# A change to a kernel

A Trainium2 kernel in raw Bass. Each change is traced through the code before it is run; then its result is given, and at the end why.

## The inputs

From the reference program:

~~~python
D_MODEL = 1024
BATCH = 1
SEQ = 1024
DEPTH = 1
CHUNK = 64
N_MIXERS = 3
N_HEADS = 16
HEAD_DIM = D_MODEL // N_HEADS
Q_BLOCK = 128
SG_CHUNK = 128
SG_WIDTH = D_MODEL
SG_GROUPS = 8
SG_GROUP_DIM = SG_WIDTH // SG_GROUPS
CONV_WIDTH = 31
D_FF = 4 * D_MODEL
N_A = (DEPTH + 2) // N_MIXERS
N_B = (DEPTH + 1) // N_MIXERS
N_C = DEPTH // N_MIXERS
EPS = 1e-6
D_MIX = D_MODEL
D_POOL = D_MIX // 4
POOL_WINDOWS = (2, 4, 8, 16)
N_POOL_GROUPS = len(POOL_WINDOWS)
POOL_GROUP = D_POOL // N_POOL_GROUPS
D_RWKV = D_MIX - D_POOL
HEAD_SIZE = 64
N_RWKV_HEADS = D_RWKV // HEAD_SIZE
D_DECAY_LORA = 64
D_AAA_LORA = 64
D_GATE_LORA = 128
D_RWKV_IN = 3 * D_RWKV + D_DECAY_LORA + D_AAA_LORA + D_GATE_LORA
D_IN = D_POOL + D_RWKV_IN
N_GROUPS = 4
EXPERTS_PER_GROUP = 8
N_EXPERTS = N_GROUPS * EXPERTS_PER_GROUP
TOP_K = 2
D_EXPERT = D_MODEL // 4
ROW_BLOCK = 128
LN_EPS = 1e-5
LNX_EPS = 64e-5
DEEPNORM_ALPHA = (2.0 * DEPTH) ** 0.25
DEEPNORM_BETA = (8.0 * DEPTH) ** -0.25
def setup_inputs(seed=0):
    out = dict(first_inputs(seed))
    for name, value in second_inputs(seed + 1).items():
        if name != "x":
            out[name + "_2"] = value
    return out
def setup_inputs(seed=0):
    import zlib
    import numpy as np
    out = dict(_drawn_inputs(seed))
    spreads = {}
    factors = {'norm_mix': 4.219,
     'fox_q_norm': 5.695,
     'fox_k_norm': 6.257,
     'a0_2': 4.622,
     'k_k_2': 23.644,
     'k_a_2': 3.193,
     'lnx_b_2': 28.92,
     'ln1_b_2': 3.768,
     'router_group_b_2': 4.998,
     'router_expert_b_2': 7.635,
     'ln2_b_2': 5.52,
     'w_up_2': 4.148,
     'lnx_g_2': 3.401}
    for name, (base, spread) in spreads.items():
        noise = np.random.default_rng([zlib.crc32(name.encode()), seed]).standard_normal(out[name].shape)
        drawn = base * np.exp(spread * noise) if base else spread * noise
        out[name] = __import__('jax').numpy.asarray(drawn.astype(out[name].dtype))
    for name, factor in factors.items():
        out[name] = (out[name] * factor).astype(out[name].dtype)
    return out
~~~

## The kernel

This version passes the check below. Parts that the changes do not touch are left out, as marked.

~~~python
from contextlib import ExitStack
import concourse.bass as bass
from concourse import mybir
F32 = mybir.dt.float32
BF16 = mybir.dt.bfloat16
I32 = mybir.dt.int32
U32 = mybir.dt.uint32
ALU = mybir.AluOpType
ACT = mybir.ActivationFunctionType
AX = mybir.AxisListType
P = 128
S = 1024
D = 1024
# ... lines 14 to 16 left out
HEADS = 16
# ... lines 18 to 32 left out
    def ps(self, name, shape, dt=F32):
        return self.stack.enter_context(self.nc.psum_tensor(f"{self.tag}_{name}", shape, dt))
    def sem(self, name):
        handle = self.stack.enter_context(self.nc.semaphore(f"{self.tag}_{name}"))
        USED.append(handle)
        return handle
# ... lines 39 to 53 left out
    ident = scope.sb("ident", [P, P])
# ... lines 55 to 57 left out
        cleared = c.sem("cleared")
# ... lines 59 to 73 left out
        last = nc.tensor.matmul(pmod[:, m:m + 1], lhsT=acc[m // KT][:, (m % KT) * P:(m % KT + 1) * P],
                                rhs=ones[:, 0:1], start=True, stop=True)
# ... lines 76 to 80 left out
    shift, scale = turned_rows(bank)
    bias, norm = KT, 7 * KT
# ... lines 83 to 91 left out
    bias, norm = KT + 3 * n * KT, KT + (6 + n) * KT
# ... lines 93 to 99 left out
def stage_norm_qkv(nc, x, cols1, w_ada, w_f, b_f, w_qkv, qk_gain, main, xres, modc, cols, silu, hT, wf, fb, ss, f_rows, gates, norm, gain, ident):
# ... lines 101 to 111 left out
    BLOCKS_OF = {"c11": (0, 0), "c22": (1, 1), "c21": (1, 0), "c12": (0, 1)}
# ... lines 113 to 117 left out
        ps = s.ps("ps", [P, 8, NB])
# ... lines 119 to 551 left out
        turn = s.ps("turn", [P, 2, NB])
# ... lines 553 to 837 left out
QB = NB // 2
def finish_pass(nc, dve, C, gate, xres, t1, ended, base, copied):
# ... lines 840 to 845 left out
    def row(c, t, n, from_step):
        cs = slice(n * NB, (n + 1) * NB)
        dve.wait_ge(ended, from_step)
        scaled = step(nc.vector.tensor_tensor(c, c, gate[:, cs], ALU.mult))
# ... lines 850 to 879 left out
def stage_out_mlp(nc, main, tail, early, w1, w2, w_head, xres, ada_acc, b_ada, cols, modc, gates, ones, ident):
# ... lines 881 to 885 left out
    with Scope(nc, "mlp") as s:
# ... lines 887 to 891 left out
        ps = s.ps("ps", [P, 8, NB])
# ... lines 893 to 957 left out
        def bank(n, name):
            extra = 0 if n < 2 else min(2 * (n - 1), 8)
            return (7 * n + PRODUCTS.index(name) + extra) % 8
# ... lines 961 to 987 left out
        with nc.Block() as block:
# ... lines 989 to 1253 left out
            def _(dve):
# ... lines 1255 to 1309 left out
                def down_sums(g, j, i, x):
# ... lines 1311 to 1330 left out
                    else:
                        t1, t2 = ((2 * (g % 2) + e) * P for e in range(2))
# ... lines 1333 to 1463 left out
PAIRS = 6
HS = 64
NPAR = 10
MU_R, MU_K, MU_V, W0, A0, K_K, K_A, R_K, LNX_G, LNX_B = range(NPAR)
WIN = 64
WPAIRS = S // P // 2
LEVELS = 6
# ... lines 1471 to 1474 left out
class Steps:
    def __init__(self, sem, names):
        self.sem, self.names = sem, names.split()
    def at(self, i, name):
        return i * len(self.names) + self.names.index(name) + 1
class Early:
    def __init__(self, scope, par_all):
        self.par_all = par_all
# ... lines 1483 to 1488 left out
def stage_pool(nc, main, tail, early, head_cols, pool_w, inv_count, lora_in, gate, xres, y_dram, ident, pre, A):
    PAD = 16
    LORA, POOLED = (3, 2), (1, 0)
    GROUP_ORDER = LORA + POOLED
    with Scope(nc, "pool") as s:
# ... lines 1494 to 1497 left out
        ps = s.ps("ps", [P, 8, NB])
# ... lines 1499 to 1504 left out
        mixed = main[:, 0:2, 0:D]
        c_in, blank_ready, blanked, pre_in = s.sem("c_in"), s.sem("blank_ready"), s.sem("blanked"), s.sem("pre_in")
        mm, copied, cleared, ended = s.sem("mm"), s.sem("copied"), s.sem("cleared"), s.sem("ended")
# ... lines 1508 to 1511 left out
        with nc.Block() as block:
# ... lines 1513 to 1534 left out
            def _(pe):
                def project(half, n):
                    b = place(half, n)
                    if half and b >= 4:
                        pe.wait_ge(x_taken, KT)
                    at = NB * (1 - half)
                    for k in range(KT):
                        last = nc.tensor.matmul(ps[:, b, :], lhsT=ws[:, n, k, :], rhs=xT[:, k, at:at + NB],
                                                start=(k == 0), stop=(k == KT - 1))
                    last.then_inc(mm, 1)
# ... lines 1545 to 1566 left out
            def _(act):
# ... lines 1568 to 1570 left out
                def scale_pooled(half, n):
                    i = 2 * half + POOLED.index(n)
                    act.wait_ge(pooled, i + 1)
                    nc.scalar.activation(mixed[:, n, half * NB:(half + 1) * NB], ps[:, i, :], ACT.Identity,
                                         scale=hc[:, 2 + n:3 + n]).then_inc(scaled, 1)
# ... lines 1576 to 1595 left out
            def _(dve):
# ... lines 1597 to 1608 left out
                def pool_sums(half, n):
                    hi = PAD + (half + 1) * NB
                    dve.wait_ge(copied, place(half, n) + 1)
                    src, dst, lag, start = z[:, n, :], acc[:, 0, :], 1, PAD + half * (NB - PAD)
                    for level in range(2 + 2 * n):
# ... lines 1614 to 1618 left out
                        else:
                            done(nc.vector.tensor_tensor(dst[:, lo:hi], src[:, lo:hi], src[:, lo - lag:hi - lag], ALU.add))
                            src, dst, lag = dst, acc[:, (level + 1) % 2, :], 2 * lag
# ... lines 1622 to 1643 left out
def stage_rwkv(nc, ps, main, tail, early, pre, w_rkv, lora_up, ln_rows, lora_in, w_mix, ident):
    UT = 2 * P
    UNITS = PAIRS * WPAIRS
    NW = UT // WIN
    HALVES = P // WIN
    MID = WIN // 2 - 1
    TOP = LEVELS - 1
    with Scope(nc, "rwkv") as s:
        ws, up, par_all, gains, cst, head_of, keep = pre.ws, pre.up, pre.par_all, pre.gains, pre.cst, pre.head_of, pre.keep
        xT, mixT = main[:, :, 2 * D:3 * D], main[:, :, 0:D]
# ... lines 1654 to 1659 stand in the diff
        Z = s.sb("Z", [P, 3, UT + 1])
        rkv = s.sb("rkv", [P, 3, UT])
        R, K, V = (rkv[:, n, :] for n in range(3))
        T0, LW, L, LM, SA, AG, RK, KK, SQ, EP, EN, EX = (
            early[:, n * UT:(n + 1) * UT] for n in range(12))
        ends = s.sb("ends", [P, NW + 1])
        fac_log = s.sb("fac_log", [P, NW])
        fac_exp = s.sb("fac_exp", [P, NW])
        fac_in = s.sb("fac_in", [P, NW - 1])
        n2 = s.sb("n2", [P, 2, 2])
        bon = s.sb("bon", [P, 2, 2])
        AR = early[:, 12 * UT:16 * UT].rearrange("p (a b c) -> p a b c", a=2, b=2)
# ... lines 1672 to 1684 left out
        YN = s.sb("YN", [P, 2, 2, HS])
# ... lines 1686 to 1689 left out
        def mixed(u):
            n = min(u, UNITS - 1)
            return mixT[:, 2 + n // WPAIRS, n % WPAIRS * UT:(n % WPAIRS + 1) * UT]
        w_in = [s.sem("w_in_r"), s.sem("w_in_k"), s.sem("w_in_v")]
        mixed_first, rows_in = s.sem("mixed_first"), s.sem("rows_in")
# ... lines 1695 to 1707 stand in the diff
                      "stf0 q st0 stf1 st1 stf2 st2 stf3 st3")
        pool_w = Steps(s.sem("pool_win"), "bv")
        pe_y = Steps(s.sem("pe_norm"), "back")
        act_y = Steps(s.sem("act_norm"), "y_root n0 n1 n2 n3")
        dve_y = Steps(s.sem("dve_norm"), "s0 s1 s2 s3 a0 a1 a2 a3 y_eps y_inv y_nb y_out")
        pool_y = Steps(s.sem("pool_norm"), "y_g y_bv")
        pool_a = Steps(s.sem("pool_make"), "rk")
# ... lines 1715 to 1726 left out
        def wait(eng, steps, unit, name):
            if not (isinstance(unit, int) and unit < 0):
                eng.wait_ge(steps.sem, steps.at(unit, name))
        def each_unit(eng, body, around_last=None):
            for q in range(-1, UNITS + 1):
                last = q % WPAIRS == WPAIRS - 1
                nxt = q + 1 < UNITS
# ... lines 1734 to 1738 left out
        with nc.Block() as block:
# ... lines 1740 to 1756 left out
            def _(pe):
                A_BANK, B_BANK = 6, 7
                def body(q, col, new_pair, prev, win, nxt):
# ... lines 1760 to 1778 left out
                    def project(n, halves):
                        if not nxt:
                            return
                        banks = (A_BANK, 4) if n == 0 else (B_BANK, 1)
                        if 0 in halves:
                            if new_pair:
                                pe.wait_ge(w_in[n], 16 * new_pair)
                            if n == 0:
                                wait(pe, act_a, u, "a")
                            else:
                                wait(pe, act_a, u, "g")
                                if win:
                                    wait(pe, act_w, q, "aw1")
                        for at in halves:
                            k, half = at // 2, at % 2
                            if n and at == 1:
                                wait(pe, dve_a, u, "n2")
                            for m in range(2):
                                last = nc.tensor.matmul(ps[heads(m), banks[half], 0:UT], lhsT=ws[heads(half), n, k, heads(m)],
                                                        rhs=columns(k, heads(half)), start=(k == 0), stop=(k == KT - 1))
                        if 2 * KT - 1 in halves:
                            last.then_inc(pe_a.sem, 1)
                    def gram(w):
                        for n in range(2):
                            at = (2 * w + n) * 2 * WIN
                            for i, h, e in quarters(w):
                                last = nc.tensor.matmul(ps[rows(e), 2 + h, at:at + 2 * WIN].rearrange("p (a b) -> p a b", a=2),
                                                        lhsT=KB[heads(h), w, 1 - n, rows(e)],
                                                        rhs=AR[heads(h), u % 2, :, w * P + e * WIN:w * P + (e + 1) * WIN],
# ... lines 1808 to 1814 stand in the diff
                                                     V[:, w * P:(w + 1) * P])):
                                last = nc.tensor.transpose(ps[:, w, n * P:(n + 1) * P], src, ident[:])
                        last.then_inc(pe_w.sem, 1)
                    if nxt:
# ... lines 1819 to 1822 left out
                        wait(pe, act_a, u - 1, "v")
                        wait(pe, act_w, y, "y1")
                        nc.tensor.matmul(ps[:, B_BANK, UT:2 * UT], lhsT=up[:, 2, :], rhs=lora_in[:, 1, bass.ds(col, UT)],
                                         start=True, stop=True).then_inc(pe_a.sem, 1)
                        project_keys()
                    if win:
# ... lines 1829 to 1833 left out
                        last.then_inc(pe_w.sem, 1)
# ... lines 1835 to 1840 left out
                                                            rhs=factor[heads(h), h:h + 1], start=True, stop=True)
                        return last
                    def between(l):
# ... lines 1844 to 1849 stand in the diff
                                sums_by_head(0, RK, rk_all[:, q, :]).then_inc(pe_w.sem, 1)
# ... lines 1851 to 1874 stand in the diff
                        if l == 2:
                            project(0, range(10, 13))
                        if l == 3:
                            project(2, range(1, 4))
                        if l == 4:
                            project(2, range(8, 11))
                    for l in range(1, LEVELS):
                        if win:
                            wait(pe, dve_w, q, f"ti{l - 1}")
# ... lines 1884 to 1886 left out
                            last.then_inc(pe_w.sem, 1)
                        between(l)
                        if win:
                            wait(pe, act_w, q, f"x{l}")
                            if l == 1:
                                wait(pe, act_w, q, "tx_1")
                            else:
                                wait(pe, dve_w, q, f"tx{l - 1}")
                            if l == TOP and nxt:
                                wait(pe, dve_a, u, "r_z")
                            for i, w, h, e, at in crossed():
                                if l < TOP:
                                    last = nc.tensor.matmul(ps[rows(e), 2 + h, w * WIN:(w + 1) * WIN], lhsT=TX[rows(at), i, :],
                                                            rhs=XS[rows(at), i, :], start=True, stop=True)
                                else:
                                    last = nc.tensor.matmul(ps[rows(at), 4, i * WIN:(i + 1) * WIN], lhsT=XS[rows(at), i, :],
                                                            rhs=TX[rows(at), i, :], start=True, stop=True)
                            last.then_inc(pe_w.sem, 1)
# ... lines 1905 to 1910 stand in the diff
                                last = gram(w)
                            last.then_inc(pe_a.sem, 1)
# ... lines 1913 to 1921 stand in the diff
                            if w == tile:
# ... lines 1923 to 1928 stand in the diff
                        return ps[heads(h), (4 if w == 0 else 0) + e, 0:HS]
                    def y_from_v(w):
                        for i, h, e in quarters(w):
                            nc.tensor.matmul(y_out(h, w, e), lhsT=GM[rows(e), h, w, 3, :], rhs=tm[rows(e), w, 2, heads(h)],
# ... lines 1933 to 1957 left out
                    if nxt:
                        wait(pe, act_a, u, "v")
                    else:
                        wait(pe, act_w, y, "y1")
                    y_from_v(0)
                    wait(pe, act_w, q, "gh0")
                    e_from_v(0)
                    wait(pe, act_w, q, "gh1")
                    for w in range(2):
                        for i, h, e in quarters(w):
                            last = nc.tensor.matmul(ps[heads(h), 2 + e, w * WIN:(w + 1) * WIN], lhsT=GH[rows(e), i, 0, :],
# ... lines 1969 to 1974 stand in the diff
                    for w in range(2):
                        for i, h, e in quarters(w):
                            last = nc.tensor.matmul(ps[heads(h), e, w * HS:(w + 1) * HS], lhsT=GH[rows(e), i, 0, :],
                                                    rhs=tm[rows(e), w, 0, heads(h)], start=True, stop=True)
                    last.then_inc(pe_w.sem, 1)
                    y_from_h(0)
                    e_from_h(0).then_inc(pe_w.sem, 1)
                    wait(pe, act_w, q, "z")
                    wait(pe, dve_w, y, "st3")
                    wait(pe, pe_w, q, "own0")
                    e_state(0)
                    e_from_v(1)
                    e_from_h(1).then_inc(pe_w.sem, 1)
# ... lines 1988 to 2004 left out
                    if nxt:
                        gram(1).then_inc(pe_a.sem, 1)
                    wait(pe, pe_w, q, "own2")
                    y_state(2)
                    y_state(3).then_inc(pe_w.sem, 1)
                def mix_first(n):
                    if n == 0:
                        pe.wait_ge(mix_in, 32)
                        wait(pe, act_w, UNITS - 1, "y1")
                        wait(pe, dve_w, UNITS - 1, "st3")
                        wait(pe, dve_y, (PAIRS - 1) * WPAIRS, "y_out")
# ... lines 2016 to 2022 stand in the diff
            def _(act):
                def body(q, col, new_pair, prev, win, nxt):
                    u, y = q + 1, q - 1
                    def make(*args, **kw):
                        if nxt:
                            nc.scalar.activation(*args, **kw).then_inc(act_a.sem, 1)
                    def copy(steps, dst, src):
# ... lines 2030 to 2035 stand in the diff
                            if l == 1:
                                wait(act, act_w, q, "tx_1")
                            copy(act_w, XS[:].rearrange("p (h w) t -> p h (w t)", h=2), ps[:, 2:4, 0:2 * WIN])
                    if nxt:
                        wait(act, dve_a, u - 1, "fac_in")
# ... lines 2041 to 2043 left out
                    if win:
                        wait(act, pe_w, q, "turn")
# ... lines 2046 to 2050 left out
                        for w in range(2):
                            for h in range(2):
                                nc.scalar.activation(tm[:, w, 0, heads(h)], ps[:, w, P + h * HS:P + (h + 1) * HS], ACT.Identity,
                                                     scale=n2[:, w, h:h + 1]).then_inc(act_w.sem, 1)
                        wait(act, dve_w, q, "tx0")
                        for e in range(2):
                            copy(act_w, TX[rows(1 - e), 2:4, :], XS[rows(e), 2:4, :])
# ... lines 2058 to 2086 stand in the diff
                    if prev:
                        wait(act, dve_y, y, "y_nb")
# ... lines 2089 to 2097 stand in the diff
                        for w in range(2):
# ... lines 2099 to 2111 stand in the diff
                def body(q, col, new_pair, prev, win, nxt):
                    u, y = q + 1, q - 1
                    tt = nc.gpsimd.tensor_tensor
                    if prev:
                        gain = gains[:, (y // WPAIRS) * P:(y // WPAIRS + 1) * P].unsqueeze(1).to_broadcast([P, 2, P])
                        wait(pool, act_y, y, "n3")
                        tt(YN[:].rearrange("p w h d -> p w (h d)"), YN[:].rearrange("p w h d -> p w (h d)"), gain,
                           ALU.mult).then_inc(pool_y.sem, 1)
                        wait(pool, pool_w, y, "bv")
                        wait(pool, pool_y, y, "y_g")
                        tt(YN[:], YN[:], BV[:], ALU.add).then_inc(pool_y.sem, 1)
                        wait(pool, pool_y, y, "y_bv")
# ... lines 2124 to 2133 left out
            def _(dve):
                tt, ts, stt = nc.vector.tensor_tensor, nc.vector.tensor_scalar, nc.vector.scalar_tensor_tensor
# ... lines 2136 to 2143 left out
                def body(q, col, new_pair, prev, win, nxt):
                    u, y = q + 1, q - 1
                    def make(need, ins_of, *args, **kw):
                        if nxt:
                            if need:
                                wait(dve, dve_a, u, need)
                            ins_of(*args, **kw).then_inc(dve_a.sem, 1)
                    def norm(need, ins_of, *args, **kw):
                        if prev:
                            if need:
                                wait(dve, dve_y, y, need)
                            ins_of(*args, **kw).then_inc(dve_y.sem, 1)
# ... lines 2156 to 2160 left out
                    def get(steps, unit, name, exists):
                        if exists:
                            wait(dve, steps, unit, name)
                    def t_in(l):
                        if l < TOP:
                            get(pe_w, q, f"t{l}", win)
                            window(None, put, by_head(TI), block_of[l],
                                   ps[:, 2:4, 0:2 * WIN].rearrange("p h (w t) -> p h w t", w=2))
                            window(f"ti{l}", nc.vector.transpose, tail[:, 256:384], tail[:, 0:128])
                            for e in range(2):
                                window(None, nc.vector.transpose, tail[rows(1 - e), 384:512], tail[rows(e), 128:256])
                        else:
                            get(pe_w, q, f"u{l}", win)
                            window(f"tx{l - 1}", put, by_head(TX), block_of[l],
                                   ps[:, 4, 0:4 * WIN].rearrange("p (h w t) -> p h w t", h=2, w=2))
                    def col_of(n, table=par_all):
                        at = min(u, UNITS - 1) * NPAR + n
                        return table[:, at:at + 1]
# ... lines 2179 to 2204 left out
                    make("lw", nc.vector.tensor_tensor_scan, L[:], keep[:], LW[:], 0.0, ALU.mult, ALU.add)
                    make("scan", tt, windows(LM), windows(L), windows(L)[:, :, MID:MID + 1].to_broadcast([P, NW, WIN]), ALU.subtract)
                    make("lm", tt, EX[:], LM[:], LW[:], ALU.subtract)
                    make("lm", copy, ends[:, 1:NW + 1], windows(LM)[:, :, WIN - 1])
                    make("ends", tt, fac_log[:], ends[:, 0:NW], windows(L)[:, :, MID], ALU.add)
                    make("fac", copy, ends[:, 0:1], ends[:, NW:NW + 1])
                    if new_pair is not None:
# ... lines 2212 to 2261 stand in the diff
                           AR[:, q % 2, 1, :].rearrange("p (w e t) -> p w e t", w=2, e=HALVES), ALU.add)
                    def state_in(n):
                        get(pe_w, q, f"e{n}", win)
                        window(f"stf{n}", stt, out=ST[:, n + 1, :], in0=ps[:, (4, 0)[n // HALVES] + n % HALVES, 0:HS],
                               scalar=fac_in[:, n:n + 1], in1=STF[:], op0=ALU.mult, op1=ALU.add)
# ... lines 2267 to 2273 stand in the diff
                        window("st2", nc.vector.memset, STF[:], 0.0)
                        get(pe_w, q, "e3", win)
                        window(None, nc.vector.memset, ST[:, 0, :], 0.0)
                    else:
                        window("st2", ts, STF[:], ST[:, NW - 1, :], fac_exp[:, 0:1], None, ALU.mult)
# ... lines 2279 to 2282 left out
                    make(None, copy, fac_in[:], fac_exp[:, 1:NW])
                nc.vector.memset(ends[:], 0.0).then_inc(cleared, 1)
                nc.vector.memset(ST[:], 0.0).then_inc(cleared, 1)
                ts(halves, par_all[:], 0.5, None, ALU.mult).then_inc(cleared, 1)
                ts(rest_ka, par_all[:], -0.5, 1.0, ALU.mult, ALU.add).then_inc(cleared, 1)
# ... lines 2288 to 2294 stand in the diff
    for c in range(2):
        done(nc.vector.bn_stats(stats[:, c, :], src[:, c * NB:(c + 1) * NB]))
    done(nc.vector.bn_aggr(mv[:, 0:2], stats[:].rearrange("p a b -> p (a b)")))
    nc.vector.tensor_scalar(mv[:, 2:3], mv[:, 1:2], LN_EPS, None, ALU.add).then_inc(root_ready, 1)
    dve.wait_ge(rooted, n + 1)
    done(nc.vector.reciprocal(mv[:, 2:3], mv[:, 2:3]))
    nc.vector.tensor_scalar(plain, src, mv[:, 0:1], mv[:, 2:3], ALU.subtract, ALU.mult).then_inc(plain_ready, 1)
# ... lines 2302 to 2333 left out
def stage_mix_route(nc, ps, mixT, ws, rows, hres, h_dram, w_router, b_router, counts_in, tok_of_row, routing, w_gu, w_d, gu, dn,
# ... lines 2335 to 2339 left out
    with Scope(nc, "mixr") as s:
# ... lines 2341 to 2354 left out
        both = s.sb("both", [P, TT, EXPERTS])
# ... lines 2356 to 2373 left out
        with nc.Block() as block:
# ... lines 2375 to 2394 left out
            def _(pe):
# ... lines 2396 to 2400 left out
                def turn(t):
# ... lines 2402 to 2503 left out
            def _(dve):
                step = [0]
                tt, ts, stt, red, ttr = (nc.vector.tensor_tensor, nc.vector.tensor_scalar, nc.vector.scalar_tensor_tensor,
# ... lines 2507 to 2601 left out
def stage_experts_combine(nc, h_dram, w_gu, w_d, gu, dn, xg, over, tok_of_row, routing, y_dram, room, more_room, spare, rows, diag, hres,
                          dest, wgt, ln_rows, out_rows, ident):
    NW = 4
# ... lines 2605 to 2624 left out
        ps = s.ps("ps", [P, 2 * RING, NB])
        plist, pg, ph, py = (ps[:, 2 * n:2 * n + 2, :] for n in range(4))
# ... lines 2627 to 2638 left out
        y_out = [s.sem("y_out0"), s.sem("y_out1")]
# ... lines 2640 to 3050 left out
    ident, ones, cumul = consts
# ... lines 3052 to 3056 left out
    norm = scope.sb("norm", [P, TT, 2 * HEADS])
# ... lines 3058 to 3064 left out
    tail = scope.sb("tail", [P, 7 * NB])
# ... lines 3066 to 3071 left out
    ident, ones, cumul = consts
# ... lines 3073 to 3076 left out
            ps = x.ps("ps", [P, 8, NB])
# ... lines 3078 to 3123 left out
    src, dst = a[:, None] % WIN, a[None, :WIN]
# ... lines 3125 to 3169 left out
def kernel(**inputs):
# ... lines 3171 to 3173 left out
    I = {k: np.asarray(v) for k, v in inputs.items()}
    L = {**layouts_first(np, I), **layouts_second(np, I), **layouts_third(np, I)}
    nc = _bacc.Bacc("TRN2", target_bir_lowering=False, num_devices=1)
    arrays, A = {}, {}
# ... lines 3178 to 3180 left out
        A[name] = nc.dram_tensor(f"in_{name}", a.shape, mybir.dt.from_np(a.dtype), kind="ExternalInput").ap()
    out = nc.dram_tensor("out_0", (1, S, D), F32, kind="ExternalOutput").ap()
    h_rows = nc.dram_tensor("h_rows", (S, D), F32, kind="Internal").ap()
    f_rows = nc.dram_tensor("f_rows", (HEADS, S), F32, kind="Internal").ap()
# ... lines 3185 to 3189 left out
        main, tail, early, gates, norm = first_program(nc, A, g, xres, f_rows, consts)
# ... lines 3191 to 3194 left out
~~~

## The check

Each version is built for the chip and then run in the instruction-level simulator with its race detector on. The run must end, and the outputs must be finite and agree with the reference within bounds. A version can fail by a data race, a semaphore race, a deadlock, NaN or inf, wrong values, a read of memory that it has not written, or a refusal by the build. The simulator fills memory that was never written with NaN and refuses most reads of bytes that still belong to an earlier tile.

## Change 1, to the kernel above

~~~diff
--- before.py
+++ after.py
@@ -1654,6 +1654,8 @@
         halves = tail[:, 768:768 + UNITS * NPAR]
         rest_ka = tail[:, 1024:1024 + UNITS * NPAR]
         rk_all = tail[:, 1280:1280 + 2 * UNITS].rearrange("p (u h) -> p u h", h=2)
+        mu_first, mu_count = min(MU_R, MU_K, MU_V), 3
+        rest_mu = tail[:, 1280 + 2 * UNITS:1280 + (2 + mu_count) * UNITS].rearrange("p (u m) -> p u m", m=mu_count)
         causal = cst[:, 0:4, :].rearrange("p a b -> p (a b)")
         level = [cst[:, 4 + n, :] for n in range(LEVELS)]
         same_place = cst[:, 4 + LEVELS, :]
@@ -1695,13 +1697,13 @@
         up_in, cleared, zeroed, mix_in = s.sem("up_in"), s.sem("cleared"), s.sem("zeroed"), s.sem("mix_in")
         pe_l = Steps(s.sem("pe_lora"), "wa")
         pe_a = Steps(s.sem("pe_make"), "g k kk_sum r v gram")
-        act_a = Steps(s.sem("act_make"), "w a k g ag kk_sq kk ep en ex fac r v")
-        dve_a = Steps(s.sem("dve_make"), "lw scan lm lx ends fac ends_on k_d k k_a sq_max n2 "
-                      "r_z r_d r sakk A B K v_z v_d v R carry fac_in")
-        pe_w = Steps(s.sem("pe_win"), "turn ak_v x1 t1 x2 bonus t2 " +
-                     " ".join(f"x{l} t{l}" for l in range(3, TOP)) + f" x{TOP} u{TOP} gh0 gh1 q z own0 "
+        act_a = Steps(s.sem("act_make"), "w a k k_part g ag ep en ex fac kk_sq kk r r_part v v_part")
+        dve_a = Steps(s.sem("dve_make"), "lw scan lm lx ends fac ends_on k sq_max n2 k_a "
+                      "r_z sakk A v_z B K r R v carry fac_in")
+        pe_w = Steps(s.sem("pe_win"), "turn ak_v x1 t1 x2 t2 " +
+                     " ".join(f"x{l}" + " bonus" * (l == 3) + f" t{l}" for l in range(3, TOP)) + f" x{TOP} u{TOP} gh0 gh1 q z own0 "
                      "e0 own1 e1 y_half e2 own2 e3 y")
-        act_w = Steps(s.sem("act_win"), "tmkv aw0 aw0_0 aw0_1 b0 b1 b2 b3 tx_0 tx_1 aw1 " + " ".join(f"x{l}" for l in range(1, LEVELS)) +
+        act_w = Steps(s.sem("act_win"), "tmkv aw0 aw0_0 aw0_1 b0 b1 b2 b3 tx_0 tx_1 x1 aw1 " + " ".join(f"x{l}" for l in range(2, LEVELS)) +
                       " gh0 gh1 z y0 y1")
         dve_w = Steps(s.sem("dve_win"), "gb0 gb1 gb2 gb3 ab0 ab1 tx0_0 tx0 gk ti0_0 ti0 ti1 tx1_0 tx1_1 tx1 ti2 tx2_0 tx2_1 tx2 bon "
                       "ti3 tx3_0 tx3_1 tx3 ti4 tx4_0 tx4_1 tx4 tx5 "
@@ -1808,7 +1810,7 @@
                                                         start=True, stop=True)
                         return last
                     if win:
-                        wait(pe, dve_a, q, "R")
+                        wait(pe, dve_a, q, "v")
                         wait(pe, dve_w, y, "st3")
                         for w in range(2):
                             for n, src in enumerate((AR[:, q % 2, 0, w * P:(w + 1) * P], KB[:, w, 1, :], KB[:, w, 0, :],
@@ -1844,6 +1846,8 @@
                         if l == 1:
                             project(0, range(0, 4))
                         if l == 2:
+                            project(0, range(7, 10))
+                        if l == 3:
                             if win:
                                 wait(pe, act_w, q, "aw1")
                                 wait(pe, pool_a, q, "rk")
@@ -1851,24 +1855,23 @@
                             if nxt:
                                 wait(pe, act_a, u, "kk_sq")
                                 sums_by_head(2, SQ, head_of).then_inc(pe_a.sem, 1)
-                            project(0, range(7, 10))
-                        if l == 3:
                             project(0, range(13, 16))
                             project(2, range(0, 1))
                         if l == 4:
                             project(2, range(4, 8))
                         if l == 5:
-                            if prev:
-                                if nxt:
-                                    wait(pe, dve_a, u, "n2")
-                                elif win:
-                                    wait(pe, dve_w, q, "bon")
-                                wait(pe, pool_y, y, "y_bv")
-                                for w in range(2):
-                                    last = nc.tensor.transpose(ps[:, 5, w * P:(w + 1) * P], YN[:, w, :, :].rearrange("p h d -> p (h d)"),
-                                                               ident[:])
-                                last.then_inc(pe_y.sem, 1)
                             project(2, range(11, 13))
+                    def turn_back(bank):
+                        if prev:
+                            if nxt:
+                                wait(pe, dve_a, u, "n2")
+                            elif win:
+                                wait(pe, dve_w, q, "bon")
+                            wait(pe, pool_y, y, "y_bv")
+                            for w in range(2):
+                                last = nc.tensor.transpose(ps[:, bank, w * P:(w + 1) * P], YN[:, w, :, :].rearrange("p h d -> p (h d)"),
+                                                           ident[:])
+                            last.then_inc(pe_y.sem, 1)
                     def behind(l):
                         if l == 1:
                             project(0, range(4, 7))
@@ -1905,6 +1908,7 @@
                         behind(l)
                     project(2, range(13, 16))
                     if not win:
+                        turn_back(5)
                         if nxt:
                             wait(pe, dve_a, u, "R")
                             for w in range(2):
@@ -1913,9 +1917,7 @@
                         return
                     wait(pe, dve_w, q, f"tx{TOP}")
                     wait(pe, act_w, q, "aw1")
-                    if prev:
-                        wait(pe, dve_y, y, "y_out")
-                    elif nxt:
+                    if nxt:
                         wait(pe, dve_a, u, "n2")
                     for tile in range(2):
                         for i, w, h, e, at in crossed():
@@ -1923,6 +1925,7 @@
                                 last = nc.tensor.matmul(ps[rows(e), 4 - 2 * w + h, 0:P], lhsT=TX[rows(at), i, :],
                                                         rhs=AW[rows(at), i, :, :].rearrange("p a b -> p (a b)"), start=True, stop=True)
                         last.then_inc(pe_w.sem, 1)
+                    turn_back(0)
                     def y_out(h, w, e):
                         return ps[rows(e), 6 + h, 0:HS]
                     def e_out(h, w, e):
@@ -1969,6 +1972,8 @@
                                                     rhs=GM[rows(e), h, w, 1, :], start=True, stop=True)
                     last.then_inc(pe_w.sem, 1)
                     wait(pe, dve_w, q, "bon")
+                    if prev:
+                        wait(pe, dve_y, y, "y_out")
                     if nxt:
                         wait(pe, dve_a, u, "n2")
                         wait(pe, dve_a, u, "v_z")
@@ -2016,7 +2021,7 @@
                     for k in range(KT):
                         nc.tensor.matmul(ps[:, n, :], lhsT=mixT[:, k, 0:P], rhs=main[:, k, D + n * NB:D + (n + 1) * NB],
                                          start=(k == 0), stop=(k == KT - 1)).then_inc(mixed_first, 1)
-                pe.wait_ge(cleared, 5)
+                pe.wait_ge(cleared, 6)
                 each_unit(pe, body, mix_first)
                 pe.wait_ge(mixed_first, 2 * KT)
             @block.scalar
@@ -2030,6 +2035,8 @@
                         nc.scalar.copy(dst, src).then_inc(steps.sem, 1)
                     def bank(b):
                         return ps[:, b, 0:UT]
+                    def part_now(n, now, dst=T0):
+                        make(dst[:], now, ACT.Identity, scale=rest_mu[:, min(u, UNITS - 1), n - mu_first:n - mu_first + 1])
                     def x_out(l):
                         if win:
                             wait(act, pe_w, q, f"x{l}")
@@ -2058,29 +2065,32 @@
                     if nxt:
                         wait(act, pe_a, u, "k")
                         copy(act_a, Z[:, 1, 1:], bank(7))
+                        part_now(MU_K, bank(7))
                         copy(act_a, mixed(u), ps[:, 7, UT:2 * UT])
+                    x_out(1)
                     if win:
                         wait(act, pe_w, q, "ak_v")
                         copy(act_w, AW[:].rearrange("p (h w) a d -> p h w a d", h=2)[:, :, :, 1, :],
                              ps[:, 0:2, 0:2 * HS].rearrange("p h (w d) -> p h w d", w=2))
-                    x_out(1)
                     if nxt:
                         wait(act, act_a, u, "a")
                         make(AG[:], SA[:], ACT.Identity, bias=rest_ka[:, u * NPAR + K_A:u * NPAR + K_A + 1],
                              scale=halves[:, u * NPAR + K_A:u * NPAR + K_A + 1])
+                        wait(act, dve_a, u, "fac")
+                        make(EP[:], LM[:], ACT.Exp)
+                        make(EN[:], LM[:], ACT.Exp, scale=-1.0)
+                        make(EX[:], EX[:], ACT.Exp)
+                        make(fac_exp[:], fac_log[:], ACT.Exp)
+                    x_out(2)
+                    if nxt:
                         wait(act, dve_a, u, "k")
                         make(SQ[:], K, ACT.Square, scale=par_all[:, u * NPAR + K_K:u * NPAR + K_K + 1])
                         make(KK[:], K, ACT.Identity, scale=par_all[:, u * NPAR + K_K:u * NPAR + K_K + 1])
-                        make(EP[:], LM[:], ACT.Exp)
-                        make(EN[:], LM[:], ACT.Exp, scale=-1.0)
-                        make(EX[:], EX[:], ACT.Exp)
-                    if nxt:
-                        make(fac_exp[:], fac_log[:], ACT.Exp)
-                    x_out(2)
+                    x_out(3)
                     if prev:
                         wait(act, dve_y, y, "y_eps")
                         nc.scalar.activation(rstd[:, 1, :], rstd[:, 0, :], ACT.Sqrt).then_inc(act_y.sem, 1)
-                    x_out(3)
+                    x_out(4)
                     if nxt:
                         wait(act, pe_a, u, "r")
                         copy(act_a, Z[:, 0, 1:], bank(6))
@@ -2089,9 +2099,10 @@
                         for n in range(4):
                             nc.scalar.activation(YN[:, n // 2, n % 2, :], Y[:, n // 2, n % 2, :], ACT.Identity,
                                                  scale=rstd[:, 1, n:n + 1], bias=rstd[:, 2, n:n + 1]).then_inc(act_y.sem, 1)
-                    x_out(4)
                     x_out(5)
                     if nxt:
+                        wait(act, dve_a, u, "r_z")
+                        part_now(MU_R, Z[:, 0, 1:])
                         wait(act, pe_a, u, "v")
                         copy(act_a, Z[:, 2, 1:], bank(7))
                     if win:
@@ -2099,13 +2110,17 @@
                             wait(act, pe_w, q, f"gh{w}")
                             copy(act_w, GH[:].rearrange("p (h w) a d -> p h w (a d)", w=2)[:, :, w, :],
                                  ps[:, 4 - 2 * w:6 - 2 * w, 0:P])
+                    if nxt:
+                        wait(act, dve_a, u, "v_z")
+                        part_now(MU_V, Z[:, 2, 1:], KK)
+                    if win:
                         wait(act, pe_w, q, "z")
                         copy(act_w, ZT[:].rearrange("p (w e) d -> p w e d", e=HALVES),
                              ps[:, 0:HALVES, 0:2 * HS].rearrange("p e (w d) -> p w e d", w=2))
                         for w in range(2):
                             wait(act, pe_w, q, ("y_half", "y")[w])
                             copy(act_w, Y[:, w, :, :], ps[:, 6:8, 0:HS])
-                act.wait_ge(cleared, 5)
+                act.wait_ge(cleared, 6)
                 each_unit(act, body)
             @block.gpsimd
             def _(pool):
@@ -2212,50 +2227,47 @@
                         wait(dve, dve_a, u - 1, "carry")
                         nc.vector.memset(Z[:, :, 0:1], 0.0).then_inc(zeroed, 1)
                         dve.wait_ge(zeroed, new_pair + 1)
-                    get(act_a, u, "k", nxt)
-                    make(None, tt, T0[:], Z[:, 1, 0:UT], Z[:, 1, 1:], ALU.subtract)
+                    t_in(1)
+                    get(act_a, u, "k_part", nxt)
                     get(pool_a, q, "rk", win and nxt)
-                    make("k_d", stt, out=K, in0=T0[:], scalar=col_of(MU_K), in1=Z[:, 1, 1:], op0=ALU.mult, op1=ALU.add)
-                    t_in(1)
-                    get(act_a, u, "kk", nxt)
-                    make(None, tt, K, K, AG[:], ALU.mult)
+                    make(None, stt, out=K, in0=Z[:, 1, 0:UT], scalar=col_of(MU_K), in1=T0[:], op0=ALU.mult, op1=ALU.add)
                     t_in(2)
                     get(pe_w, q, "bonus", win)
                     get(pool_w, y, "bv", win and prev)
+                    get(pe_a, u, "kk_sum", nxt)
                     window(None, copy, bon[:].rearrange("p w h -> p h w"), ps[:, 0:2, 0:2])
-                    get(pe_a, u, "kk_sum", nxt)
                     get(act_w, q, "b3", win and nxt)
                     make(None, ts, n2[:].rearrange("p w h -> p h w"), ps[:, 0:2, 2:4], 2.0, 2e-24, ALU.mult, ALU.max)
                     make("sq_max", rec, n2[:].rearrange("p w h -> p (w h)"), n2[:].rearrange("p w h -> p (w h)"))
+                    get(act_a, u, "kk", nxt)
+                    make(None, tt, K, K, AG[:], ALU.mult)
+                    t_in(3)
                     get(act_y, y, "y_root", prev)
                     norm(None, rec, rstd[:, 1, :], rstd[:, 1, :])
                     norm("y_inv", stt, out=rstd[:, 2, :], in0=mv[:, :, 0], scalar=-1.0, in1=rstd[:, 1, :], op0=ALU.mult, op1=ALU.mult)
-                    t_in(3)
                     get(act_a, u, "r", nxt)
                     make(None, tt, Z[:, 0, 1:], ps[:, 4, 0:UT], Z[:, 0, 1:], ALU.add)
-                    make("r_z", tt, T0[:], Z[:, 0, 0:UT], Z[:, 0, 1:], ALU.subtract)
                     t_in(4)
-                    make("r_d", stt, out=R, in0=T0[:], scalar=col_of(MU_R), in1=Z[:, 0, 1:], op0=ALU.mult, op1=ALU.add)
                     make(None, stt, out=SA[:], in0=SA[:], scalar=1.0, in1=KK[:], op0=ALU.add, op1=ALU.mult)
+                    t_in(5)
+                    get(act_a, u, "ex", nxt)
+                    get(pe_w, q, "turn", win)
+                    make(None, stt, out=AR[:, u % 2, 0, :], in0=KK[:], scalar=-1.0, in1=EX[:], op0=ALU.mult, op1=ALU.mult)
+                    get(act_a, u, "v", nxt)
+                    make(None, tt, Z[:, 2, 1:], ps[:, 1, 0:UT], Z[:, 2, 1:], ALU.add)
                     if prev:
                         gate_then_out = mixed(y)
                         wait(dve, act_a, y, "g")
                         wait(dve, pe_y, y, "back")
-                        norm(None, stt, out=gate_then_out, in0=ps[:, 5, 0:UT], scalar=par_all[:, y * NPAR + LNX_B:y * NPAR + LNX_B + 1],
+                        norm(None, stt, out=gate_then_out, in0=ps[:, 0 if win else 5, 0:UT],
+                             scalar=par_all[:, y * NPAR + LNX_B:y * NPAR + LNX_B + 1],
                              in1=gate_then_out, op0=ALU.add, op1=ALU.mult)
-                    t_in(5)
-                    get(act_a, u, "ex", nxt)
-                    get(pe_w, q, "turn", win)
-                    make(None, stt, out=AR[:, u % 2, 0, :], in0=KK[:], scalar=-1.0, in1=EX[:], op0=ALU.mult, op1=ALU.mult)
                     make("sakk", tt, KB[:, :, 1, :], tiles(SA), tiles(EN), ALU.mult)
                     make("k_a", tt, KB[:, :, 0, :], K.rearrange("p (w t) -> p w t", w=2), tiles(EN), ALU.mult)
                     get(dve_a, q, "fac_in", win)
                     window(None, ts, STF[:], ST[:, 0, :], fac_in[:, 0:1], None, ALU.mult)
-                    get(act_a, u, "v", nxt)
-                    make(None, tt, Z[:, 2, 1:], ps[:, 1, 0:UT], Z[:, 2, 1:], ALU.add)
-                    make("v_z", tt, T0[:], Z[:, 2, 0:UT], Z[:, 2, 1:], ALU.subtract)
-                    make("v_d", stt, out=V, in0=T0[:], scalar=col_of(MU_V), in1=Z[:, 2, 1:], op0=ALU.mult, op1=ALU.add)
-                    make("r", tt, AR[:, u % 2, 1, :], R, EP[:], ALU.mult)
+                    get(act_a, u, "r_part", nxt)
+                    make("r_z", stt, out=R, in0=Z[:, 0, 0:UT], scalar=col_of(MU_R), in1=T0[:], op0=ALU.mult, op1=ALU.add)
                     get(pe_w, q, "q", win)
                     window(None, tt, QT[:].rearrange("p (w e) t -> p w e t", e=HALVES),
                            ps[:, 2:2 + HALVES, 0:2 * WIN].rearrange("p e (w t) -> p w e t", w=2),
@@ -2267,7 +2279,10 @@
                         if n + 1 < NW - 1:
                             window(f"st{n}", ts, STF[:], ST[:, n + 1, :], fac_in[:, n + 1:n + 2], None, ALU.mult)
                     state_in(0)
+                    make("r", tt, AR[:, u % 2, 1, :], R, EP[:], ALU.mult)
                     state_in(1)
+                    get(act_a, u, "v_part", nxt)
+                    make("v_z", stt, out=V, in0=Z[:, 2, 0:UT], scalar=col_of(MU_V), in1=KK[:], op0=ALU.mult, op1=ALU.add)
                     make("v", copy, Z[:, :, 0:1], Z[:, :, UT:UT + 1])
                     state_in(2)
                     if new_pair is not None or not nxt:
@@ -2288,7 +2303,9 @@
                 tt(rk_all, head_of[:].unsqueeze(1).to_broadcast([P, UNITS, 2]),
                    par_all[:].rearrange("p (u n) -> p u n", n=NPAR)[:, :, R_K:R_K + 1].to_broadcast([P, UNITS, 2]),
                    ALU.mult).then_inc(cleared, 1)
-                dve.wait_ge(cleared, 5)
+                ts(rest_mu, par_all[:].rearrange("p (u n) -> p u n", n=NPAR)[:, :, mu_first:mu_first + mu_count], -1.0, 1.0,
+                   ALU.mult, ALU.add).then_inc(cleared, 1)
+                dve.wait_ge(cleared, 6)
                 each_unit(dve, body)
                 dve.wait_ge(dve_y.sem, dve_y.at(UNITS - 1, "y_out"))
 def layer_norm_steps(nc, dve, src, plain, stats, mv, g_row, b_row, n, done, root_ready, rooted, plain_ready):
~~~

### Trace

1. The hunks, in diff order.
   - `rest_mu` is added: `tail` columns 1328 to 1400 (`UNITS` = 6*4 = 24).
   - The `Steps` lists `act_a`, `dve_a`, `pe_w` and `act_w` are reordered.
   - PE: the turn wait moves from `R` to `v`; `bonus`, `kk_sum` and `project(0, range(7, 10))` are regrouped; `turn_back(bank)` uses bank 0 after gh in a window, else bank 5; the `y_out` wait moves from before gh to before z.
   - `cleared` goes from 5 to 6 on PE, ACT and DVE.
   - ACT: `part_now` writes T0 (K, R) and KK (V); `x_out` calls and the exponentials move.
   - DVE: three subtractions go; K, R, V become one `stt` each; t_in, n2, k_a, v_z, y_out and `R` move; `rest_mu` is filled.

2. Does each list match its issue order?
   - ACT makes: k, k_part, g, ag, ep, en, ex, fac, kk_sq, kk, r, r_part, v, v_part, as listed.
   - DVE after ends_on: K (k), max (sq_max), reciprocal (n2), K*AG (k_a), Z0 add (r_z), SA (sakk), AR0 (A), Z2 add (v_z), KB1 (B), KB0 (K), R (r), AR1 (R), V (v), Z copy (carry), fac_in, as listed.
   - PE: the join over l = 3, 4 gives `x3 bonus t3 x4 t4`; `between(3)` runs after x3 and before t3.
   - `act_w` has x1 before aw1, as `x_out(1)` now precedes that copy.
   - `pe_a`: kk_sum precedes `project(0, range(13, 16))`, which raises r. All counts agree.

3. Arithmetic and filling. `rest_mu` = -mu + 1 for parameters 0 to 2. K = mu*Z_prev + (1-mu)*Z_now equals the old mu*(Z_prev - Z_now) + Z_now. `.then_inc(cleared, 1)` is the sixth increment, and ACT waits for 6 before its first use. The scale is a [P, 1] operand, which the Trainium skill (ScalarE: Activation LUTs) allows. Other users of `tail` 1328 to 1400 would stand in unprinted lines; the printed slices (0:512, 768, 1024, 1280:1328) stay clear.

4. Is T0 safe with two engines? ACT writes it for K, DVE reads it after `get(act_a, u, "k_part", nxt)`, and ACT rewrites it after `wait(act, dve_a, u, "r_z")`, which lies past k. DVE reads it for R after `r_part`. The next unit's first write follows `wait(act, dve_a, u - 1, "fac_in")`, past r. Unprinted decay lines could touch T0; no printed line does.

5. Is KK safe as the V part? Its readers, sakk and A, are issued before v_z, and `wait(act, dve_a, u, "v_z")` precedes the write. DVE reads it behind `v_part`. The next KK write follows that unit's k, after this v. `Z[:, 2, 1:]` is final at v_z, and `Z[:, 0, 1:]` at r_z.

6. K in place: SQ and KK read K after `wait(act, dve_a, u, "k")`; K*AG waits for `kk`, the later of the two. AG precedes kk on ACT. RK's old inputs are protected by `get(pool_a, q, "rk", win and nxt)` before K is written; R is written later still.

7. Early exponentials: `wait(act, dve_a, u, "fac")` covers lm, lx and fac, so LM, EX and fac_log are complete. Earlier readers of EP, EN, EX and fac_exp finished by fac_in of u-1. The single wait suffices.

8. Banks 0 and 1. `bonus` and `kk_sum` write columns 0:2 and 2:4 after aw1 has been read. DVE now takes both waits before copying `bon`, so PE's kk_sum write cannot meet that read; the Trainium skill on PSUM warns that disjoint columns of one bank still collide. `project(2, range(1, 4))` enters bank 1 after n2, and n2 lies behind bon.

9. Does `turn_back(0)` strike live data? Before it, PE waited for aw1, and then for n2 (or bon at q = 23). Those end the turn and sum reads of bank 0. Gh writes banks 4, 5, 2, 3. After it, y_from_v uses 6 and 7, e_from_v(0) uses 4 and 5, q uses 2 and 3. Z writes 0 and 1 only after the added `wait(pe, dve_y, y, "y_out")`, and after v_z for bank 1. At q = 0 `prev` is false, so neither end exists. At q = 24 both ends choose bank 5.

10. Gh lost its y_out wait. Gh0 writes banks 4 and 5, and bank 5 no longer holds the turned-back rows in a window, so that wait has no object there. At q = 24 there is no gh. `mix_first` enters bank 0 after st3 of unit 23, and DVE read unit 22's bank 0 before that.

11. Deadlock, middle trip. DVE t_in(1) needs t1, hence ACT x1, which follows k_part and g; those need only PE's keys. K precedes t_in(2). ACT x2 needs PE x2, from ti1; then kk_sq needs k, already issued. PE at l = 3 waits for ti2, aw1, rk and kk_sq; none needs x3. DVE then passes bonus, kk_sum and kk. ACT emits x3, y_root, x4, r; DVE t_in(3) needs x3, r_z needs r, t_in(4) needs x4. PE's l = 5 wait for r_z has r_z ahead of t_in(4). No cycle so far.

12. Tail of the trip. ACT n0..n3 need y_nb, placed before DVE's wait for r. Then x5, r_part, v. DVE t_in(5), A, v_z follow; PE gh, then y_bv, which needs n3. DVE y_out needs `back`. PE z needs y_out and v_z. ACT's v_part sits between gh1 and z and needs v_z only, which precedes y_out. The chain closes without a loop.

13. `R` now follows state_in(0), so a PE wait on R ahead of e0 would lock. The printed part from gh through own1 holds no R wait in a window; the gram(0) wait must lie in the unprinted lines before `gram(1)`, after own1, and R needs only e0. `v` follows state_in(1), which needs e1; PE asks for v only at the next turn, and DVE has it by then.

14. V and the turn: `wait(pe, dve_a, q, "v")` replaces `R` exactly because V moved behind R. V's overwrite for u is behind `get(pe_w, q, "turn", win)`. KB writes stay behind that wait too. YN is rewritten only after the next y_nb, past y_out and so past `back`.

15. Forecast. No fault is met on the printed lines. The riskiest new access is the turned-back write into bank 0, closed before by aw1 and n2 and after by the moved y_out wait. What remains is unprinted use of T0 or of `tail` 1328 to 1400. A pass is expected.

Verdict before the run: it passes the check (chance of passing: 85 in 100).

### Result

The version passed the check. It also gave the right result on a Trainium2 chip.

## Why change 1 passed

A near version failed with a data race:

~~~text
PsumBankConflict: PSUM bank conflict (core 0): DVE READ(mixing_ps) and the earlier PE WRITE(mixing_ps) both use PSUM bank 0, partitions 0-31, and nothing orders them: the earlier instruction is PE instruction #4203 and engine DVE is only synchronized with PE instructions through #4198.
Prior Instruction I-13911 :  PE Matmult out=[dt.float32@mixing_ps_set+3:[[4096, 64], [1, 1]]] in=[dt.float32@pre_head_of_set:[[2, 64], [1, 1]], dt.float32@all_early_set+2176:[[4096, 64], [1, 64]]] start_tensor_calc=True stop_tensor_calc=True tile_size=(64, 64) tile_position=(0, 0) 
[cut]
~~~

From that version to this one (the hunks that bear on the fault; 17 others are left out):

~~~diff
--- before.py
+++ after.py
@@ -2216,20 +2228,19 @@
                         nc.vector.memset(Z[:, :, 0:1], 0.0).then_inc(zeroed, 1)
                         dve.wait_ge(zeroed, new_pair + 1)
-                    get(act_a, u, "k", nxt)
-                    make(None, tt, T0[:], Z[:, 1, 0:UT], Z[:, 1, 1:], ALU.subtract)
                     t_in(1)
+                    get(act_a, u, "k_part", nxt)
                     get(pool_a, q, "rk", win and nxt)
-                    make("k_d", stt, out=K, in0=T0[:], scalar=col_of(MU_K), in1=Z[:, 1, 1:], op0=ALU.mult, op1=ALU.add)
+                    make(None, stt, out=K, in0=Z[:, 1, 0:UT], scalar=col_of(MU_K), in1=T0[:], op0=ALU.mult, op1=ALU.add)
                     t_in(2)
                     get(pe_w, q, "bonus", win)
                     get(pool_w, y, "bv", win and prev)
+                    get(pe_a, u, "kk_sum", nxt)
                     window(None, copy, bon[:].rearrange("p w h -> p h w"), ps[:, 0:2, 0:2])
-                    get(pe_a, u, "kk_sum", nxt)
                     get(act_w, q, "b3", win and nxt)
                     make(None, ts, n2[:].rearrange("p w h -> p h w"), ps[:, 0:2, 2:4], 2.0, 2e-24, ALU.mult, ALU.max)
                     make("sq_max", rec, n2[:].rearrange("p w h -> p (w h)"), n2[:].rearrange("p w h -> p (w h)"))
-                    t_in(3)
                     get(act_a, u, "kk", nxt)
                     make(None, tt, K, K, AG[:], ALU.mult)
+                    t_in(3)
                     get(act_y, y, "y_root", prev)
                     norm(None, rec, rstd[:, 1, :], rstd[:, 1, :])
~~~

The tightest place is PSUM bank 0, where `sums_by_head(0, RK, rk_all[:, q, :])` and `sums_by_head(2, SQ, head_of)` write disjoint columns. The second waits only for `kk_sq`, never for DVE's copy into `bon`. The line that keeps it right is `get(pe_a, u, "kk_sum", nxt)`, placed ahead of `window(None, copy, bon[:]...`.

The near version has that `get` one line later, after the copy. Its message names a PE write whose input is `pre_head_of` and whose output starts at column 3. That is a `kk_sum` matmul: `early` offset 2176 lies in SQ, which starts at 8 * 256 = 2048. DVE was synchronized with PE only through #4198, likely the end of `bonus`. The DVE read is not printed by name; the copy into `bon` is the likely one.

Before the change the same late `get` was harmless. Both sums were issued in `between(2)`, ahead of t2, and DVE had passed `t_in(2)`. Matmuls complete in program order by the Trainium skill on TensorE. With the sums in `between(3)`, t2 no longer covers them.

The rule is that engines must be ordered per bank and quadrant, whatever the columns. It comes from the message and from the skill's page on PSUM.

The trace in hindsight. The forecast was right. Step 8 decided it: "DVE now takes both waits before copying `bon`", with the warning on disjoint columns of one bank. It did not name t2 as the earlier protection.



Step 13 placed a gram(0) wait in left-out lines, which is a guess, and steps 3 and 4 rested on unprinted users of `tail` and T0. The pass settles those doubts for the checker, and the correct chip result agrees with it.

To carry over. When matmul groups move to a later stage, find which later wait on that queue had covered them by program order, and check that every other-engine read of the same PSUM bank and quadrant is still ordered with all groups writing it, one way or the other, even at other columns.
